# A change to a kernel

A Trainium2 kernel in Tile. Each change is traced through the code before it is run; then its result is given, and at the end why.

## The inputs

From the reference program:

~~~python
D_MODEL = 1024
BATCH = 1
SEQ = 1024
DEPTH = 2
GRID_W = 64
CTX_LEN = 256
BRANCH = 256
MIX_WIDTH = 4 * BRANCH
CONV_K = 3
ATT_HEADS = 4
ATT_KV_HEADS = 2
HEAD_DIM = 64
ROPE_THETA = 10000.0
Q_BLOCK = 128
HG_HEADS = 4
HG_DK = BRANCH // HG_HEADS
HG_DV = BRANCH // HG_HEADS
HG_CHUNK = 64
FN_GROUPS = 4
FN_DIM = BRANCH // FN_GROUPS
EPS = 1e-6
IN_SPLITS = (256, 256, 256, 256,
             256, 128, 128, 256,
             256, 256, 256, 256, 256,
             256, 256)
IN_COLS = 3584
DEPTH_2 = 1
N_ATTN_HEADS = 16
QK_NOPE_DIM = 64
QK_ROPE_DIM = 32
V_HEAD_DIM = 64
Q_LORA_RANK = 384
KV_LORA_RANK = 256
ATTN_SCALE = (QK_NOPE_DIM + QK_ROPE_DIM) ** -0.5
N_SSD_HEADS = 16
SSD_HEAD_DIM = 64
SSD_GROUPS = 2
HEADS_PER_GROUP = N_SSD_HEADS // SSD_GROUPS
SSD_STATE = 128
SSD_CONV = 5
SSD_CHUNK = 128
D_INNER = N_SSD_HEADS * SSD_HEAD_DIM
GN = SSD_GROUPS * SSD_STATE
XBC_WIDTH = D_INNER + 2 * GN
ATTN_WIDTH = N_ATTN_HEADS * V_HEAD_DIM
D_FF = 2816
FFN_CONV = 3
def setup_inputs(seed=0):
    out = dict(first_inputs(seed))
    for name, value in second_inputs(seed + 1).items():
        if name != "x":
            out[name + "_2"] = value
    return out
def setup_inputs(seed=0):
    import zlib
    import numpy as np
    out = dict(_drawn_inputs(seed))
    spreads = {}
    factors = {'ctx': 8.0,
     'c_ctx': 6.066,
     'q_norm_g': 8.0,
     'k_norm_g': 8.0,
     'hgrn_lb': 5.538,
     'hgrn_norm_g': 3.657,
     'ctx_2': 3.024,
     'q_norm_2': 8.0,
     'ssd_conv_b_2': 5.704,
     'ssd_d_2': 7.409,
     'ffn_conv_b_2': 8.0}
    for name, (base, spread) in spreads.items():
        noise = np.random.default_rng([zlib.crc32(name.encode()), seed]).standard_normal(out[name].shape)
        drawn = base * np.exp(spread * noise) if base else spread * noise
        out[name] = __import__('jax').numpy.asarray(drawn.astype(out[name].dtype))
    for name, factor in factors.items():
        out[name] = (out[name] * factor).astype(out[name].dtype)
    return out
~~~

## The kernel

This version passes the check below. Parts that the changes do not touch are left out, as marked.

~~~python
from contextlib import ExitStack
from itertools import chain, cycle
import numpy as np
import concourse.bacc as bacc
import concourse.bass as bass
import concourse.tile as tile
from concourse import mybir
from concourse.bass_utils import run_bass_kernel_spmd
F32 = mybir.dt.float32
F32R = mybir.dt.float32r
I32 = mybir.dt.int32
U32 = mybir.dt.uint32
# ... lines 13 to 15 left out
PSUM = bass.MemoryType.PSUM
DRAM = bass.MemoryType.DRAM
P = 128
T = 1024
TC = 256
TA = T + TC
D = 1024
EPS = 1e-6
LAT = ((0, 512), (512, 512))
CTX = ((T, TC),)
ALL = LAT + CTX
# ... lines 27 to 30 left out
IN_TILES = ("q0 q1 k0 v0 hq0 hq1 ff0 ff1 fb0 fb1 hi0 hi1 fu0 fu1 cc0 cv0 cz0 cb0 cc1 cv1 cz1 cb1 "
            "az0 az1 hz0 hz1 fz0 fz1").split()
IN2_COLS = dict(cq=0, ckv=384, z=672, xs=1696, B=2720, C=2976)
IN2_TILES = ("cq0 cq1 cq2 ckv0 ckv1 kd0 B0 B1 C0 C1 xs0 xs1 xs2 xs3 xs4 xs5 xs6 xs7 z0 z1 z2 z3 z4 z5 z6 z7").split()
# ... lines 35 to 41 left out
                    ("a_log", 1), ("dt_bias", 1)):
        VEC[name] = (at, n)
        at += n
    return at
NVEC = _vec_layout()
def f32(t):
    return t.bitcast(F32)
EB, EH, EL, LOG, TAIL, MX, LAG = 3, 3, 3, (), 2, 4, 1
NP = 2
MM = 0.213
# ... lines 52 to 57 stand in the diff
HO_ORDER = 0, 1, 2, 3, 6, 7, 4, 5
MO = 5, 36
MO_ORDER = [8, 0, 9, 1, 10, 2, 11, 3, 12, 4, 13, 5, 14, 6, 15, 7]
ENG_C = lambda k: (k.V,)
ENG_L = lambda k: (k.V,)
SW = 6.0, 0.4, 1.2, 1.5, 2.0
HG_WAIT = 14.0, 1.0, 3.0, 2.0, 2.0, 3.0
class Kern:
    def __init__(self, tc, ctx):
        self.tc = tc
        self.nc = nc = tc.nc
        self.V, self.G, self.S, self.PE = nc.vector, nc.gpsimd, nc.scalar, nc.tensor
        self.const = ctx.enter_context(tc.tile_pool(name="const", bufs=1))
        self.tp = ctx.enter_context(tc.tile_pool(name="tp", bufs=2))
        self.dram = ctx.enter_context(tc.tile_pool(name="dr", bufs=1, space=DRAM))
        self.ps = ctx.enter_context(tc.tile_pool(name="ps", bufs=2, space=PSUM))
# ... lines 74 to 77 left out
        self.lane, self.owed = iter(()), 0.0
# ... lines 79 to 81 left out
    def setup(self, io):
        V, G, S = self.V, self.G, self.S
# ... lines 84 to 95 left out
        for b in range(2):
            t = self.const.tile([P, 8, 4], F32R, name=f"act{b}")
            for s in range(2):
                a = act[:, 2 * b + s, :].rearrange("p (k o) -> p k o", o=1)
                S.activation(t[:, :, s:s + 1], a, AF.Copy)
                V.tensor_tensor(t[:, :, 2 + s:3 + s], a, f32(t)[:, :, s:s + 1], op=ALU.subtract)
            self.act.append(t)
# ... lines 103 to 109 left out
    def load(self, out, in_):
        self.nc.sync.dma_start(out=out, in_=in_)
    def store(self, out, in_):
        self.nc.sync.dma_start(out=out, in_=in_)
    def psum(self, tag="mm", shape=(P, 512), bufs=None):
        bufs = bufs or {"mm": 3, "t": 3, "o": 2}[tag]
        return self.ps.tile(list(shape), F32, tag=tag, name=tag, bufs=bufs)
    def tmp(self, tag, shape=(P, 512), dt=F32, bufs=2):
        bufs = {"sp": 3, "acc": 1}.get(tag, bufs)
        return self.tp.tile(list(shape), dt, tag=tag, name=tag, bufs=bufs)
    def ctmp(self, pool, tag, shape, bufs):
        return pool.tile(list(shape), F32, tag=tag, name=tag, bufs=bufs)
# ... lines 122 to 125 left out
    def held(self, pool, tag, n):
        return pool.tile([P, n], F32, tag=f"{tag}_{n}", name=tag, bufs=1 if n == TC else 2)
    def evac(self, out, in_, scale=None):
        self.flip ^= 1
        if self.flip:
            self.S.activation(out, in_, AF.Copy, scale=1.0 if scale is None else scale)
# ... lines 132 to 135 left out
    def fill(self, n):
        self.calls += 1
        return next(self.filler, 0.0) if n and self.calls % n == 0 else 0.0
    def dense(self, us):
        self.owed += us
        while self.owed > 0:
            step = next(self.lane, us)
# ... lines 143 to 146 left out
    def dense_to(self, out, names):
        while not all(x in out for x in names.split()):
            next(self.lane)
            self.owed = 0.0
    def weights(self, ap, n, width=P, subs=None, raws=None):
        out = []
        for a in range(0, n, WTILE):
            m = min(WTILE, n - a)
            raw = (raws or self.wp).tile([P, WTILE], F32, tag="wr", name="wr", bufs=14 if raws else 3)[:, :m]
            hi = self.wp.tile([P, WTILE], F32R, tag="wh", name="wh", bufs=6)[:, :m]
            lo = self.wp.tile([P, WTILE], F32R, tag="wl", name="wl", bufs=6)[:, :m]
            self.load(raw, ap[:, a:a + m])
            self.S.activation(hi, raw, AF.Copy)
            (next(subs) if subs else self.G).tensor_tensor(lo, raw, f32(hi), op=ALU.subtract)
            out += [(hi[:, k:k + width], lo[:, k:k + width]) for k in range(0, m, width)]
        return out
    def mm3(self, out, terms):
        n, i = 3 * len(terms), 0
        for (ah, al), (bh, bl) in terms:
            for a, b in ((ah, bh), (ah, bl), (al, bh)):
                self.PE.matmul(out, a, b, start=i == 0, stop=i == n - 1)
                i += 1
    def rsqrt(self, v, n, tag="rs"):
        V = self.V
        i = self.tmp(tag + "i", (P, 32), I32)
# ... lines 172 to 174 left out
        for it in range(3):
            t = self.tmp(tag + "t", (P, 32))
            V.tensor_tensor(t[:, :n], y, y, op=ALU.mult)
            V.scalar_tensor_tensor(t[:, :n], t[:, :n], -0.5, v, op0=ALU.mult, op1=ALU.mult)
            z = self.tmp(tag + "y", (P, 32))
# ... lines 180 to 182 left out
    def rstd(self, sq, n, count, heads=1):
        s = self.psum("t")
        self.rstd_sum(s, sq, n, heads)
# ... lines 186 to 194 left out
    def rstd_spread(self, r, n, heads):
        nt = n // P
# ... lines 197 to 206 left out
    def split(self, hi, lo, x):
        self.S.activation(hi, x, AF.Copy)
        self.V.tensor_tensor(lo, x, f32(hi), op=ALU.subtract)
    def modulation(self, w, act, bias, tiles, out, subs=None, raws=None):
        V, PE = self.V, self.PE
        subs = subs or cycle((V,))
        for j in tiles:
            row = self.psum()[0:4]
            for c in range(4):
                parts = self.weights(w[j // 4, c], 1024, 512, subs, raws)
# ... lines 217 to 233 left out
        self.V.scalar_tensor_tensor(out, scale, 1.0, gb, op0=ALU.add, op1=ALU.mult)
        return out
    def sumsq(self, tiles, n, engine=None):
# ... lines 237 to 256 left out
    def project(self, ws, x, k_tiles, blocks, uses, fill=2, order=None):
        wks = [self.weights(w, k_tiles * P) for w in ws]
        for t0, n in blocks:
# ... lines 260 to 262 left out
            for wk, use in zip(wks, uses):
                ps = self.psum()[:, :n]
# ... lines 265 to 274 left out
    def run_all(self, lane):
        for _ in lane:
            pass
    def silu2(self, out, x, t):
        self.S.activation(t, x, AF.Tanh, scale=0.5)
        self.V.scalar_tensor_tensor(out, t, 1.0, x, op0=ALU.add, op1=ALU.mult)
# ... lines 281 to 286 left out
    def hybrid_in(self, x, layer, w_in, need_ctx, names, out):
        names = names.split()
        while names:
            now = names[:2] if names[0] == "fu0" else names[:1]
            names = names[len(now):]
            blocks = ALL if need_ctx or now[0][:2] in ("k0", "v0", "ff", "fb", "hi") else LAT
# ... lines 293 to 299 left out
    def hybrid_conv_in(self, pool, x, layer, w_in, need_ctx, y):
        V, G, S = self.V, self.G, self.S
        blocks = ALL if need_ctx else LAT
# ... lines 303 to 326 left out
    def gqa_heads(self, pool, src, n, gain):
        V, S = self.V, self.S
# ... lines 329 to 332 left out
        for t0, m in ALL:
# ... lines 334 to 340 left out
        for t0, m in ALL:
# ... lines 342 to 346 left out
            if t0 < T:
                rope = self.ctmp(pool, "rope", (P, 2, 512), 1)
# ... lines 349 to 356 left out
        V = self.V
# ... lines 358 to 364 left out
        V.tensor_reduce(r, m, axis=AX.X, op=ALU.min)
# ... lines 366 to 369 left out
    def weigh(self, pool, out, keys, n, scores, v, beside, pieces):
        V, G, S, PE = self.V, self.G, self.S, self.PE
        o = self.psum("o")[:, :n]
        es, waiting, sent = [], [], []
# ... lines 374 to 378 left out
        done = 0
        for i, j in enumerate(keys):
# ... lines 381 to 390 left out
            waiting.append((v(j), hi, lo))
# ... lines 392 to 399 left out
        for _ in beside or ():
# ... lines 401 to 405 left out
    def weigh_end(self):
# ... lines 407 to 410 left out
        V, S, PE = self.V, self.S, self.PE
        n = o.shape[1]
        nq = n // P
# ... lines 414 to 427 left out
        V, G, S = self.V, self.G, self.S
# ... lines 429 to 439 left out
        V, S = self.V, self.S
# ... lines 441 to 455 left out
    def gqa_queries(self, pool, src, layer, n):
        V, S = self.V, self.S
        x = self.gqa_heads(pool, src, n, self.qg[:, layer:layer + 1])
        qs = []
# ... lines 460 to 466 left out
    def gqa(self, pool, layer, src, need_ctx, y):
        n = TA if need_ctx else T
        self.small = "t"
        kd = self.dram.tile([P, TA], F32, name=f"kr_{layer}")
        self.store(kd, self.gqa_heads(pool, src["k0"], TA, self.vec("k_norm_g", layer, 1)))
        vt = self.gqa_values(pool, src["v0"])
        ks, qs = {}, {}
# ... lines 474 to 484 left out
        def weigh(i, t0, m, h, b, beside, pieces):
            def scores(j):
                s = self.psum("t")[:, :m]
                cs = slice(j * P, (j + 1) * P)
# ... lines 489 to 491 left out
            keys = range(TA // P) if t0 < T else range(T // P, TA // P)
# ... lines 493 to 512 left out
        V, S = self.V, self.S
# ... lines 514 to 527 left out
        V.tensor_tensor(self.lb_diff, self.log_1mlb, self.log_lb, op=ALU.subtract)
    def hgrn_gates(self, pool, src, layer, d, c):
        V, S = self.V, self.S
# ... lines 531 to 534 left out
        S.activation(e, e, AF.Exp, scale=-1.0)
        S.activation(e, e, AF.Ln, bias=1.0)
        V.scalar_tensor_tensor(lf, x, 0.0, e, op0=ALU.min, op1=ALU.subtract)
        V.tensor_tensor(k, lf, x, op=ALU.subtract)
# ... lines 539 to 541 left out
        S.activation(e, lf, AF.Abs, bias=self.lb_diff[:, d, c:c + 1])
        S.activation(k, k, AF.Exp, bias=self.log_1mlb[:, d, c:c + 1])
        S.activation(e, e, AF.Exp, scale=-1.0)
        S.activation(e, e, AF.Ln, bias=1.0)
        V.tensor_scalar(lf, lf, self.log_1mlb[:, d, c:c + 1], self.log_lb[:, d, c:c + 1], op0=ALU.add, op1=ALU.max)
        V.tensor_tensor(lf, lf, e, op=ALU.add)
        return lf, k
    def hgrn(self, pool, layer, src, need_ctx, y):
        V, G, S, PE = self.V, self.G, self.S, self.PE
# ... lines 551 to 565 left out
        for c in range(2):
# ... lines 567 to 575 left out
            keys, cums, ends = [], [], []
            for d, nm in ((0, "ff"), (1, "fb")):
# ... lines 578 to 596 left out
                for (t0, n), kt in zip(ALL, kts):
                    self.dense(HG_WAIT[1])
                    t = self.psum("t")
                    for j in range(n // P):
                        cs, ks = slice(j * P, (j + 1) * P), slice(t0 + j * P, t0 + (j + 1) * P)
# ... lines 602 to 620 left out
    def hgrn_block(self, pool, layer, c, t0, n, src, vt, state, mask, cum, key, y):
        V, G, S, PE = self.V, self.G, self.S, self.PE
# ... lines 623 to 631 left out
        def operands(lv):
# ... lines 633 to 642 left out
            qv, kv = halves(qh, b), halves(kh, b)
# ... lines 644 to 655 left out
        for lv in range(len(HG_LEVELS) + 1):
# ... lines 657 to 660 left out
            for h in range(2):
                r = slice(64 * h, 64 * h + 64)
                s = self.psum("t")
                for j in range(m):
                    cs = slice(j * P, (j + 1) * P)
# ... lines 666 to 672 left out
        qd = []
# ... lines 674 to 680 left out
        for j in range(m):
            cs = slice(j * P, (j + 1) * P)
# ... lines 683 to 689 left out
        sq = temp()
        S.activation(sq, os_, AF.Square, scale=0.5)
# ... lines 692 to 699 left out
    def fourier(self, pool, src, t0, n, chan, alt, pos, y):
        V, G, S, PE = self.V, self.G, self.S, self.PE
# ... lines 702 to 716 left out
        nt = nh // P
# ... lines 718 to 733 left out
        for c in range(2):
            cs = slice(c * P, (c + 1) * P)
# ... lines 736 to 764 left out
    def hybrid_out(self, pool, layer, y, src, w_out, h_old, gate, t0, n, beside):
        V, G, S = self.V, self.G, self.S
        s = int(t0 >= T)
        hs, ls = {}, {}
# ... lines 769 to 806 left out
    def hybrid_mix(self, layer, io, x, need_ctx, inputs, close_x):
        def pool_of(name, side="left"):
            return self.tc.tile_pool(name=f"{name}{layer}", bufs=1, side=side, reuse_waits="tile")
        w = io["w_in"][layer]
        y = [self.dram.tile([P, TA], F32, name=f"y{layer}_{k}") for k in range(8)]
        src = {}
# ... lines 813 to 845 left out
    def first_block(self, io):
        tc, V = self.tc, self.V
        def pool_x(name):
            ctx = ExitStack()
            return ctx.enter_context(tc.tile_pool(name=name, bufs=1, side="right", reuse_waits="tile")), ctx
# ... lines 851 to 855 left out
        def inputs():
            with tc.tile_pool(name="start", bufs=6, side="left", reuse_waits="tile") as sp:
                first = self.modulation(io["w_mod"][0], self.act[0], self.vec("b_mod", 0, 24), (8, 12, 0, 4), mod[0],
                                        cycle((V, self.G, V)), sp)
                def load(t0, n):
                    s = int(t0 >= T)
                    out = []
                    for k in range(8):
                        out.append(sp.tile([P, n], F32, name=f"h{t0}_{k}", bufs=1))
                        self.load(out[-1], h[s][k * P:(k + 1) * P, t0 - s * T:t0 - s * T + n])
                    return out
                next(first)
                next(first)
                next(first)
                tiles = load(*LAT[0])
                sums = self.sumsq(tiles, 512)
                self.run_all(first)
                gain = self.gain(mod[0][:, 8:16], self.vec("norm_g", 0, 8), "gain0")
                for t0, n in ALL:
                    s = int(t0 >= T)
                    if t0:
                        tiles = load(t0, n)
                        sums = self.sumsq(tiles, n)
                        yield 5.0
                    yield from self.normed(xp, tiles, sums, t0, n, [gain[:, k, s:s + 1] for k in range(8)],
                                           [mod[0][:, k, s:s + 1] for k in range(8)], x)
        self.filler = chain(
# ... lines 883 to 885 left out
        y, src = self.hybrid_mix(0, io, x, True, inputs(), xctx.close)
# ... lines 887 to 890 left out
        def inputs1(y, src, xp, x):
            with tc.tile_pool(name="out0", bufs=1, side="left", reuse_waits="tile") as pool:
                more = iter(())
                for t0, n in ALL:
                    s = int(t0 >= T)
                    ts, sums = self.hybrid_out(pool, 0, y, src, io["w_out"][0], h, mod[0][:, 16:24], t0, n, more)
                    if s == 0:
                        for m, t in enumerate(ts):
                            self.store(h1[0][m * P:(m + 1) * P, t0:t0 + n], t)
                    more = self.normed(xp, ts, sums, t0, n, [gain1[:, k, s:s + 1] for k in range(8)],
                                       [mod[1][:, k, s:s + 1] for k in range(8)], x)
                yield 5.0
                yield from more
        y, src = self.hybrid_mix(1, io, x, False, inputs1(y, src, xp, x), xctx.close)
        self.rp = self.rows.enter_context(tc.tile_pool(name="rows", bufs=1, side="right", reuse_waits="tile"))
# ... lines 906 to 910 left out
        def normed2(pool, ts, sums, t0, n):
# ... lines 912 to 914 left out
            yield 3.0
            r = self.rstd_spread(r, n, 1)
            sums = self.tmp("sp")[:, :n]
            for k, t in enumerate(ts):
                V.scalar_tensor_tensor(t, t, self.vec("final_g", k, 1), r, op0=ALU.mult, op1=ALU.mult)
                self.store(x1[k * P:(k + 1) * P, t0:t0 + n], t)
                self.add_square(sums, t, k == 0)
            yield 14.0
            yield from self.normed(xp, ts, sums, t0, n, [gain[:, k, 0:1] for k in range(8)],
                                   [mod2[:, k, 0:1] for k in range(8)], x)
        def inputs2(y, src):
            with tc.tile_pool(name="out1", bufs=1, side="left", reuse_waits="tile") as pool:
                def context():
                    ts, sums = [], self.tmp("sp")[:, :TC]
                    for k in range(8):
                        if k % 2 == 0:
                            t = pool.tile([P, 512], F32, tag="h", name="h", bufs=10)
                        ts.append(t[:, k % 2 * TC:k % 2 * TC + TC])
                        self.load(ts[-1], io["ctx2T"][k * P:(k + 1) * P])
                        self.add_square(sums, ts[-1], k == 0)
                    yield
                    yield from self.normed(cp, ts, sums, T, TC, [gain[:, k, 1:2] for k in range(8)],
                                           [mod2[:, k, 1:2] for k in range(8)], x)
                more = context()
                for t0, n in LAT:
                    ts, sums = self.hybrid_out(pool, 1, y, src, io["w_out"][1], h1, mod[1][:, 16:24], t0, n, more)
                    more = normed2(pool, ts, sums, t0, n)
                yield 5.0
                yield from more
        return x, x1, mod2, inputs2(y, src), xctx, cctx
    def second_in(self, x, w_in, names, blocks, out, done, engines):
        V, G, S = self.V, self.G, self.S
        engines = cycle(engines)
        for name in names.split():
# ... lines 949 to 951 left out
            if name not in out:
                out[name] = self.dram.tile([P, TA], F32, name=f"s2_{name}")
            if kind not in ("xs", "B", "C"):
                yield from self.project([w], x, 8, blocks, [self.spill(out[name])], 1)
                done[name] = True
                continue
            n_all = sum(n for _, n in blocks)
            first = blocks[0][0]
# ... lines 960 to 962 left out
            yield from self.project([w], x, 8, blocks,
                                    [lambda t0, n, ps: self.evac(u[:, 2 + t0 - first:2 + t0 - first + n], ps)], 1)
            j = {"xs": 0, "B": 8, "C": 10}[kind] + i
            cw, b = self.ssd_half[:, 5 * j:5 * j + 5], self.ssd_half[:, 60 + j:61 + j]
            for t0, n in blocks:
                s0 = t0 - first
                c = self.tmp("sp")
                t = c[:, n:] if n == TC else self.tmp("sp")
                c = c[:, :n]
                E = next(engines)
# ... lines 973 to 978 left out
                self.store(out[name][:, t0:t0 + n], t)
            done[name] = True
    def normed_store(self, temp, src, blocks, gain, out):
        for t0, n in blocks:
            ts = []
            for x in src:
                t = temp()[:, :n]
                self.load(t, x[:, t0:t0 + n])
                ts.append(t)
            self.dense(4.0)
            s = self.psum("t")
            self.rstd_sum(s, self.sumsq(ts, n), n, 1)
            r = self.rstd_root(s, n // P, len(src) * P)
            self.dense(4.0)
            r = self.rstd_spread(r, n, 1)
            for k, t in enumerate(ts):
                self.V.scalar_tensor_tensor(t, t, gain[:, k:k + 1], r, op0=ALU.mult, op1=ALU.mult)
                self.store(out[k][:, t0:t0 + n], t)
    def parts(self, pool, src, blocks):
        out = {}
        for t0, n in blocks:
            hs, ls = [], []
            for k, x in enumerate(src):
                t = self.ctmp(pool, "np", (P, 512), 3)[:, :n]
                self.load(t, x[:, t0:t0 + n])
                hs.append(pool.tile([P, n], F32R, name=f"np{t0}_{k}"))
                ls.append(pool.tile([P, n], F32R, name=f"nq{t0}_{k}"))
                self.split(hs[-1], ls[-1], t)
            out[t0] = hs, ls
        return out
# ... lines 1009 to 1090 stand in the diff
            G.memset(f32(qt[h])[zero], 0.0)
            G.memset(f32(kt[h])[zero], 0.0)
            G.memset(f32(kt[h])[MLA_TOP[h], 0], 1.0)
        def operands(p, h):
            self.dense_to(done, f"q{p} q{8 + p // 2} k{p}")
            if p == 0:
                G.dma_start(out=kt[h][MLA_ROT[h]], in_=krd)
            G.dma_start(out=qt[h][32 * h:32 * h + 96], in_=qd[2 * p + h])
# ... lines 1099 to 1105 stand in the diff
            def scores(a, c):
                c0, w = ALL[c]
                s = self.psum()[:, :w]
                PE.matmul(s, qt[h][:, 0, t0 + a * P:t0 + (a + 1) * P], kt[h][:, 0, c0:c0 + w])
                return s
            return self.put_max(qt[h][MLA_TOP[h], 1, t0:t0 + m], m // P, [w for _, w in ALL], scores)
        def weigh(p, h, t0, m, beside):
            def scores(j):
                s = self.psum("t")[:, :m]
                kh, kl = (kt[h][:, a, j * P:(j + 1) * P] for a in range(2))
                qh, ql = (qt[h][:, a, t0:t0 + m] for a in range(2))
                PE.matmul(s, kh, qh, start=True, stop=False)
                PE.matmul(s, kh, ql, start=False, stop=False)
                PE.matmul(s, kl, qh, start=False, stop=True)
                return s
            a, v = (2 * p + h) % 4, vt[p // 2]
            self.weigh(pool, y[p][64 * h:64 * h + 64, t0:t0 + m], range(nk), m, scores, lambda j: v[:, j, a], beside, 12)
        operands(0, 0)
        vt, last = {0: values(0)}, None
        operands(0, 1)
# ... lines 1126 to 1132 stand in the diff
                    now = maxima(p, h, t0, m)
                    if last:
                        weigh(*last, now)
                    else:
                        for _ in now:
                            self.dense(ML[0])
                        self.dense(ML[1])
                    last = p, h, t0, m
                    if t0 == 0 and p + h:
                        nxt = 2 * p + h + 1
                        if nxt < 16:
                            operands(nxt // 2, nxt % 2)
                        if nxt % 4 == 2 and nxt // 4 < 3:
                            vt[nxt // 4 + 1] = values(nxt // 4 + 1)
        weigh(*last, None)
    def ssd_steps(self, pool, src):
        V, G, S, PE = self.V, self.G, self.S, self.PE
        nc_ = TA // P
        r, f, b = slice(64, 128), slice(64, 96), slice(96, 128)
        zt = pool.tile([P, nc_, 2, 2, 16], F32, name="zt")
        et = pool.tile([P, nc_, 2, 16], F32, name="et")
        cs = pool.tile([P, T], F32R, name="cs")
# ... lines 1155 to 1162 left out
        for t0, n in CTX + LAT:
            m, c0 = n // P, t0 // P
            x, e, dt, cum, w = (temp()[:, :n] for _ in range(5))
            def chunked(t):
                return t[r].rearrange("p (c s) -> p c s", s=P)
            self.load(x[r], src["kd0"][r, t0:t0 + n])
# ... lines 1169 to 1176 left out
            if t0 < T:
                hi = temp(F32R)
                S.activation(hi[r, :n], cum[r], AF.Copy)
                S.activation(cs[0:64, t0:t0 + n], cum[r], AF.Copy)
                V.tensor_tensor(cs[r, t0:t0 + n], cum[r], f32(hi)[r, :n], op=ALU.subtract)
            ends = self.tmp("ends", (P, 4))[:, :m]
            for q, last in ((f, P - 1), (b, 0)):
                V.tensor_copy(ends[q], cum[q].rearrange("p (c s) -> p c s", s=P)[:, :, last])
            V.tensor_tensor(chunked(w), ends[r].rearrange("p (c o) -> p c o", o=1).to_broadcast([64, m, P]), chunked(cum),
                            op=ALU.subtract)
# ... lines 1187 to 1190 left out
            V.tensor_tensor(e[r], e[r], cum[r], op=ALU.subtract)
# ... lines 1192 to 1205 left out
        return zt, et, cs, temp
    def ssd(self, pool, src, done, steps, g, sums, y):
        V, G, S, PE = self.V, self.G, self.S, self.PE
        nc_, nl = TA // P, T // P
        zt, et, cs, temp = steps
        hs = slice(8 * g, 8 * g + 8)
# ... lines 1212 to 1220 left out
        for t0, n in CTX + LAT[::-1]:
# ... lines 1222 to 1224 left out
            if t0 < T:
                t = self.psum("t")
                for j in range(m):
                    c = slice(j * P, (j + 1) * P)
# ... lines 1229 to 1234 left out
            xf = [temp() for _ in range(4)]
            for k in range(4):
                self.load(xf[k][:, :n], src[f"xs{4 * g + k}"][:, t0:t0 + n])
            for j in range(m):
# ... lines 1239 to 1244 left out
                self.store(xtok[c0 + j], u)
        enter, state = {}, {}
        def step(d, c, first):
# ... lines 1248 to 1250 left out
            V.tensor_tensor(heads(xt), heads(xt), per_head(zt[:, c, 1, d, hs]), op=ALU.mult)
# ... lines 1252 to 1256 left out
            else:
                V.tensor_tensor(heads(s), heads(state[d]), per_head(et[:, c, d, hs]), op=ALU.mult)
# ... lines 1259 to 1266 left out
        for half, (t0, n) in enumerate(LAT):
# ... lines 1268 to 1273 left out
            for p in range(4 * g, 4 * g + 4):
                def weights(head):
                    ed = []
                    for d in range(2):
                        row = 32 * d + head
                        s = self.psum("t")
                        PE.matmul(s, self.sel[:, row:row + 1].to_broadcast([P, P]), cs[:, t0:t0 + n],
                                  start=True, stop=False)
                        PE.matmul(s.rearrange("p (c s) -> p c s", s=P), self.identr,
                                  self.neg[:, d:d + 1].to_broadcast([P, 4, P]), start=False, stop=True)
                        e = temp()
                        for j in range(4):
                            S.activation(e[:, j * P:(j + 1) * P], s[:, j * P:(j + 1) * P], AF.Exp,
                                         bias=zt[:, c0 + j, 0, d, head:head + 1])
                        ed.append(e)
                    V.tensor_tensor(ed[0], ed[0], ed[1], op=ALU.add)
                    V.tensor_tensor(ed[0], ed[0], cb[:, c0:c0 + 4].rearrange("p c s -> p (c s)"), op=ALU.mult)
                    return ed[0]
                def values(h, e):
                    k = (2 * p + h - 8 * g) * 64
                    for j in range(4):
                        PE.matmul(od[64 * h:64 * h + 64, j * P:(j + 1) * P], xt[j][:, k:k + 64], e[:, j * P:(j + 1) * P])
# ... lines 1296 to 1342 left out
        V, G, S = self.V, self.G, self.S
# ... lines 1344 to 1368 left out
        V, G, S = self.V, self.G, self.S
# ... lines 1370 to 1382 left out
    def mixer_out(self, y, early, close, r_ssd, w_out, blocks, beside):
        with ExitStack() as ctx:
            xp = ctx.enter_context(self.tc.tile_pool(name="mo_x", bufs=1, side="left", reuse_waits="tile"))
            for (t0, n, _, raw, acc), more in zip(blocks, beside):
                cuts = (0, n) if n <= 512 else (0, n // 2, n)
                x = early + self.mixer_parts(xp, y, r_ssd, t0, n, MO_ORDER[len(early):])
                for m in range(8):
                    wk = self.weights(w_out[m, 0], 1024) + self.weights(w_out[m, 1], 1024)
                    for c0, c1 in zip(cuts, cuts[1:]):
                        ps = self.psum()[:, :c1 - c0]
# ... lines 1393 to 1402 left out
    def add_square(self, acc, x, first):
        q = acc if first else self.tmp("sq")[:, :x.shape[1]]
# ... lines 1405 to 1407 left out
    def mixer_end(self, x_old, block, gain):
        t0, n, x_new, raw, acc = block
        V, G = self.V, self.G
        pieces = [(a, min(a + 384, n)) for a in range(0, n, 384)]
        def roots(sums):
            out = []
            for a, b in pieces:
                s = self.psum("t")
                self.rstd_sum(s, sums[:, a:b], b - a, 1)
                out.append(self.rstd_root(s, (b - a) // P, D))
            return out
        rs = roots(acc)
        yield
        for (a, b), r in zip(pieces, rs):
            r = self.rstd_spread(r, b - a, 1)
            for m in range(8):
                t, o = self.tmp("nt")[:, :b - a], self.tmp("sp")[:, :b - a]
# ... lines 1425 to 1428 left out
                self.store(x_new[m * P:(m + 1) * P, a:b], t)
                self.add_square(acc[:, a:b], t, m == 0)
            yield
        yield
        rs = roots(acc)
        yield
        for (a, b), r in zip(pieces, rs):
            V.tensor_copy(acc[:, a:b], self.rstd_spread(r, b - a, 1))
    def ffn_in(self, pool, half, blocks, pre_gain, shift):
        V, S = self.V, self.S
        t0 = 510 * half
        xs = []
        for k in range(8):
# ... lines 1442 to 1444 left out
            for p0, p1, x, r in self.of_blocks(blocks, t0, t0 + 514):
# ... lines 1446 to 1449 left out
            V.scalar_tensor_tensor(b, t, shift[k], f32(a), op0=ALU.add, op1=ALU.subtract)
            xs.append((a, b))
        return xs
    def of_blocks(self, blocks, t0, t1):
        for b0, n, x, _, r in blocks:
            a, b = max(t0, b0), min(t1, b0 + n)
            if a < b:
                yield a, b, x[:, a - b0:b - b0], r[:, a - b0:b - b0]
    def feed_forward(self, xp, xs, blocks, w_up, w_down, pre_gain, shift, post_gain, out, more):
        V, G, S, PE = self.V, self.G, self.S, self.PE
        with ExitStack() as ctx:
            hp = ctx.enter_context(self.tc.tile_pool(name="ff_h", bufs=1, side="left", reuse_waits="tile"))
            for half in range(2):
                hs = []
                for m in range(22):
                    wg = self.weights(w_up[m, 0], 1024)
                    wv = self.weights(w_up[m, 1], 1024)
                    def up(ps, w, c0, c1):
                        self.mm3(ps[:, :c1 - c0], [(w[k], (xs[k][0][:, c0:c1], xs[k][1][:, c0:c1])) for k in range(8)])
# ... lines 1469 to 1471 left out
                    up(v, wv, 2 * half, 2 * half + 512)
                    gs = xp.tile([P, 516], F32, tag="gs", name="gs", bufs=2)
                    G.memset(gs[:, 515 * half:515 * half + 1], 0.0)
                    S.activation(gs[:, 1:259], g1[:, :258], AF.Copy)
                    S.activation(gs[:, 259:515], g2[:, :256], AF.Copy)
                    o = 2 * half
                    w, b = self.vec("ffn_conv_w", 3 * m, 3), self.vec("ffn_conv_b", m, 1)
                    c = self.ctmp(xp, "fc", (P, 514), 3)[:, :512]
# ... lines 1480 to 1486 left out
                    self.split(hi, lo, c)
                    hs.append((hi, lo))
                    next(more, None)
                if half == 0:
                    xs = self.ffn_in(xp, 1, blocks, pre_gain, shift)
                else:
                    res = [f32(xp.tile([P, 514], F32R, tag="fx", name="res", bufs=16))[:, :512] for _ in range(8)]
                fs = []
                acc = self.tmp("acc")
                for m in range(8):
                    ps = self.psum()
                    self.mm3(ps, list(zip(self.weights(w_down[m], 22 * P), hs)))
                    f = hp.tile([P, 512], F32, tag="ff", name="ff", bufs=8)
                    self.evac(f, ps)
                    self.add_square(acc, f, m == 0)
                    fs.append(f)
                r = self.rstd(acc, 512, D)
                for m, f in enumerate(fs):
                    o = res[m] if half else self.tmp(("nt", "sp")[m % 2])
                    for p0, p1, x, _ in self.of_blocks(blocks, 512 * half, 512 * half + 512):
# ... lines 1507 to 1509 left out
                    self.store(out[m * P:(m + 1) * P, 512 * half:512 * half + 512], o)
    def weight_pool(self, bufs):
        ctx = ExitStack()
        self.wp = ctx.enter_context(self.tc.tile_pool(name="wp", bufs=bufs, side="left", reuse_waits="tile"))
        return ctx
    def second_block(self, io, x, x1, mod, inputs, xctx, cctx, out):
        tc, V, G, S = self.tc, self.V, self.G, self.S
        src = {}
# ... lines 1518 to 1520 left out
        with tc.tile_pool(name="conv2c", bufs=1, side="right", reuse_waits="tile") as self.cpool:
            self.lane = self.second_in(x, w_in, "kd0 ckv0 ckv1 B0 B1 xs0 xs1 xs2 xs3 xs4 xs5 xs6 xs7", CTX, src, {},
                                       ENG_C(self))
            for us in inputs:
                self.dense(us)
            self.run_all(self.lane)
        cctx.close()
        with tc.tile_pool(name="ssd", bufs=1, side="left", reuse_waits="tile") as pool:
            done = {}
            qd = [self.dram.tile([96, 2, T], F32, name=f"qd{h}") for h in range(16)]
# ... lines 1531 to 1547 stand in the diff
        mo = ExitStack()
        def before_last():
            for t0, n in LAT:
                V.tensor_copy(r_ssd[:, t0:t0 + n], self.rstd(r_ssd[:, t0:t0 + n], n, D))
            rx = self.rows.enter_context(tc.tile_pool(name="rx", bufs=1, side="right", reuse_waits="tile"))
            for t0, n in ((0, 640), (640, 384)):
                blocks.append((t0, n, self.dram.tile([D, n], F32, name=f"x2_{t0}"),
                               self.dram.tile([D, n], F32, name=f"raw_{t0}"), rx.tile([P, n], F32, name=f"r_x{t0}")))
# ... lines 1556 to 1562 stand in the diff
            V.tensor_tensor(t, mod[:, 8 * chunk:8 * chunk + 8, 0], g, op=ALU.mult)
            return t
        g2, g5 = gated(2, self.vec("mix_post"), "g2"), gated(5, self.vec("ffn_post"), "g5")
        pre = self.gain(mod[:, 32:40], self.vec("ffn_pre"), "gainf")[:, :, 0]
        shift = [mod[:, 24 + k, 0:1] for k in range(8)]
        xs = []
        with ExitStack() as ctx:
            def first():
                yield from self.mixer_end(x1, blocks[0], g2)
                self.xp = ctx.enter_context(tc.tile_pool(name="ff_x", bufs=1, side="right", reuse_waits="tile"))
                xs.extend(self.ffn_in(self.xp, 0, blocks, pre, shift))
            self.mixer_out(y, early, mo.close, r_ssd, io["w_out_2"], blocks, (iter(()), first()))
            self.feed_forward(self.xp, xs, blocks, io["w_up"], io["w_down"], pre, shift, g5, out,
                              self.mixer_end(x1, blocks[1], g2))
    def run(self, io, out):
        self.io = io
        self.setup(io)
        with ExitStack() as self.rows, self.weight_pool(3):
# ... lines 1581 to 1590 left out
def _constants():
# ... lines 1592 to 1617 left out
    for g in range(2):
        s = slice(64 * g, 64 * g + 64)
# ... lines 1620 to 1625 left out
        return np.concatenate([np.cos(a), np.sin(a)], axis=1).astype(f32_).reshape(-1, P, n)
# ... lines 1627 to 1632 left out
    c["rope2"] = np.stack([np.tile(np.cos(ang), (4, 1)), np.tile(np.sin(ang) * sign, (4, 1))], axis=1).astype(f32_)
# ... lines 1634 to 1637 left out
def _pack_second(a):
# ... lines 1639 to 1642 left out
    kr, f, b = w[:, 640:672], w[:, 3232:3248], w[:, 3248:3264]
    kd = np.concatenate([kr, kr, f, f, b, b], axis=1)
    tiles = []
    for n in IN2_TILES:
        kind = n.rstrip("0123456789")
        i = int(n[len(kind):])
        tiles.append(_tiles(kd if kind == "kd" else w[:, IN2_COLS[kind] + i * P:IN2_COLS[kind] + (i + 1) * P])[0])
    o["w_in_2"] = np.stack(tiles)
    q = a["w_q_up_2"][0].reshape(384, 16, 96)
    o["w_q_up"] = np.concatenate([_tiles(np.ascontiguousarray(q[:, :, :64]).reshape(384, 1024)),
                                  _tiles(np.ascontiguousarray(q[:, :, 64:]).reshape(384, 512))])
    kv = a["w_kv_up_2"][0].reshape(256, 16, 128)
    o["w_k_up"] = _tiles(np.ascontiguousarray(kv[:, :, :64]).reshape(256, 1024))
    o["w_v_up"] = _tiles(np.ascontiguousarray(kv[:, :, 64:]).reshape(256, 1024), width=256)
# ... lines 1657 to 1662 left out
def _pack_first(a):
    o = {}
    o["xT"] = np.ascontiguousarray(a["x"][0].T)
    o["ctxT"] = np.ascontiguousarray(a["ctx"][0].T)
# ... lines 1667 to 1671 left out
def _vecs(a):
# ... lines 1673 to 1680 left out
    rows = lambda d: np.concatenate([pairs(d), pairs(d)])
    v.update({
# ... lines 1683 to 1689 left out
        "ffn_conv_b": _cols(a["ffn_conv_b_2"]), "a_log": rows(a["ssd_a_log_2"][0]), "dt_bias": rows(a["ssd_dt_bias_2"][0]),
# ... lines 1691 to 1701 left out
    io = {n: nc.dram_tensor(n, x.shape, mybir.dt.from_np(x.dtype), kind="ExternalInput").ap()
          for n, x in arrays.items()}
# ... lines 1704 to 1708 left out
~~~

## The check

Each version is built for the chip and then run in the instruction-level simulator with its race detector on. The run must end, and the outputs must be finite and agree with the reference within bounds. A version can fail by a data race, a semaphore race, a deadlock, NaN or inf, wrong values, a read of memory that it has not written, or a refusal by the build. The simulator fills memory that was never written with NaN and refuses most reads of bytes that still belong to an earlier tile. Tile gives a tile its slot at its first write; tiles of one tag take their slots in the order in which the code first writes them, while other ready work may be reordered; a deadlock over slots is found when the kernel is built.

## Change 1, to the kernel above

~~~diff
--- before.py
+++ after.py
@@ -52,6 +52,7 @@
 GD, GX, HW, FO_WAIT = 0.4, 2, 5, 1.5
 TINY = 1e-37
 ML = 1.0, 5.0
+QP = 2
 MLA_ROT, MLA_TOP = (slice(64, 96), slice(32, 64)), (slice(96, 97), slice(0, 1))
 NA = 1, 4, 6
 HO = 1, 3, 5, 7
@@ -1009,82 +1010,88 @@
     def split_scaled(self, out, x, scale=1.0):
         self.S.activation(out[:, 0], x, AF.Copy, scale=scale)
         self.V.scalar_tensor_tensor(out[:, 1], x, scale, f32(out)[:, 0], op0=ALU.mult, op1=ALU.subtract)
-    def mla_queries(self, pool, src, w_q, qd, done):
-        V = self.V
-        rope2 = pool.tile([P, 2, T], F32, name="rope2")
-        self.load(rope2, self.io["rope2"])
-        x = self.parts(pool, src, LAT)
-        for m in (0, 8, 1, 9, 2, 3, 4, 10, 5, 6, 11, 7):
+    def mla_operands(self, pool, src, io, kv, done):
+        V, S = self.V, self.S
+        qd, kd, krd, vd = kv
+        w_q, w_k, w_v = io["w_q_up"], io["w_k_up"], io["w_v_up"]
+        def two():
+            return pool.tile([P, 2, 512], F32R, tag="qp", name="qp", bufs=QP)
+        def rotate(t, n, t0, rows=slice(0, P)):
+            rope = pool.tile([P, 2, 512], F32, tag="rope2", name="rope2")
+            self.load(rope[rows], self.io["rope2"][rows, :, t0:t0 + 512])
+            s = self.tmp("nt")[rows, :n]
+            V.stream_shuffle(s, t, [j ^ 8 for j in range(32)])
+            V.tensor_tensor(s, s, rope[rows, 1], op=ALU.mult)
+            V.tensor_tensor(t, t, rope[rows, 0], op=ALU.mult)
+            V.tensor_tensor(t, t, s, op=ALU.add)
+        xq = self.parts(pool, src["cq"], LAT)
+        for t0, n in ALL:
+            kr = self.tmp("sq")[0:32, :n]
+            self.load(kr, src["kd0"][0:32, t0:t0 + n])
+            if t0 < T:
+                rotate(kr, n, t0, slice(0, 32))
+            q = two()[0:32, :, :n]
+            self.split(q[:, 0], q[:, 1], kr)
+            self.store(krd[:, :, t0:t0 + n], f32(q))
+        x = self.parts(pool, src["ckv"], ALL)
+        def queries(m):
             wk = self.weights(w_q[m], 384)
             for t0, n in LAT:
                 ps = self.psum()
-                self.mm3(ps, [(wk[k], (x[t0][0][k], x[t0][1][k])) for k in range(3)])
+                self.mm3(ps, [(wk[k], (xq[t0][0][k], xq[t0][1][k])) for k in range(3)])
                 yield 9 * MM
-                q = pool.tile([P, 2, 512], F32R, tag="qp", name="qp", bufs=2)
+                q = two()
                 if m < 8:
                     self.split_scaled(q, ps, float(96 ** -0.5))
                     for h in range(2):
                         self.store(qd[2 * m + h][32 * h:32 * h + 64, :, t0:t0 + n], f32(q)[64 * h:64 * h + 64])
                     continue
-                t = self.ctmp(pool, "qt", (P, 512), 2)
+                t = self.tmp("sq")
                 self.evac(t, ps, float(96 ** -0.5))
-                s = self.ctmp(pool, "qs", (P, 512), 2)
-                V.stream_shuffle(s, t, [j ^ 8 for j in range(32)])
-                V.tensor_tensor(s, s, rope2[:, 1, t0:t0 + n], op=ALU.mult)
-                V.tensor_tensor(t, t, rope2[:, 0, t0:t0 + n], op=ALU.mult)
-                V.tensor_tensor(t, t, s, op=ALU.add)
+                rotate(t, n, t0)
                 self.split(q[:, 0], q[:, 1], t)
                 for i in range(4):
                     r = 64 if i % 2 == 0 else 0
                     self.store(qd[4 * (m - 8) + i][r:r + 32, :, t0:t0 + n], f32(q)[32 * i:32 * i + 32])
             done[f"q{m}"] = True
-    def mla_keys(self, pool, src, w_k, w_v, kd, krd, vd, done):
-        V, S = self.V, self.S
-        for t0, n in ALL:
-            kr, tab, s = (self.tmp(x) for x in ("nt", "sq", "sp"))
-            kr = kr[0:32, :n]
-            self.load(kr, src["kd0"][0:32, t0:t0 + n])
-            if t0 < T:
-                tb2 = self.tmp("sp")
-                self.load(tab[0:32], self.io["rope2"][0:32, 0, t0:t0 + n])
-                self.load(tb2[0:32], self.io["rope2"][0:32, 1, t0:t0 + n])
-                V.stream_shuffle(s[0:32], kr, [j ^ 8 for j in range(32)])
-                V.tensor_tensor(s[0:32], s[0:32], tb2[0:32], op=ALU.mult)
-                V.tensor_tensor(kr, kr, tab[0:32], op=ALU.mult)
-                V.tensor_tensor(kr, kr, s[0:32], op=ALU.add)
-            q = pool.tile([32, 2, 512], F32R, tag="krp", name="krp")[:, :, :n]
-            self.split(q[:, 0], q[:, 1], kr)
-            self.store(krd[:, :, t0:t0 + n], f32(q))
-        x = self.parts(pool, src["ckv"], ALL)
-        for p in range(8):
-            if p % 2 == 0:
-                g = p // 2
-                wv = self.weights(w_v[g], 512, 256)
-                for j in range(TA // P):
-                    t0, n = next(b for b in ALL if b[0] <= j * P < b[0] + b[1])
-                    cs = slice(j * P - t0, j * P - t0 + P)
-                    ps = self.psum()[:, :256]
-                    self.mm3(ps, [((x[t0][0][k][:, cs], x[t0][1][k][:, cs]), wv[k]) for k in range(2)])
-                    yield 3 * MM
-                    v = pool.tile([P, 4, P], F32R, tag="vp", name="vp", bufs=2)
-                    pv = ps.rearrange("p (h d) -> p h d", d=64)
-                    S.activation(v[:, :, 0:64], pv, AF.Copy)
-                    V.tensor_tensor(v[:, :, 64:P], pv, f32(v)[:, :, 0:64], op=ALU.subtract)
-                    self.store(vd[g][:, j], f32(v).rearrange("p h d -> p (h d)"))
-                done[f"v{g}"] = True
+        def keys(p):
             wk = self.weights(w_k[p], 256)
             for t0, n in ALL:
                 ps = self.psum()[:, :n]
                 self.mm3(ps, [(wk[k], (x[t0][0][k], x[t0][1][k])) for k in range(2)])
                 yield 6 * MM * n / 512
-                q = pool.tile([P, 2, 512], F32R, tag="kp", name="kp", bufs=2)[:, :, :n]
+                q = two()[:, :, :n]
                 self.split(q[:, 0], q[:, 1], ps)
                 self.store(kd[p][:, :, t0:t0 + n], f32(q))
             done[f"k{p}"] = True
-    def mla(self, pool, kv, done, before_last, y):
+        def values(g):
+            wv = self.weights(w_v[g], 512, 256)
+            for j in range(0, TA // P, 2):
+                q = two()
+                for i in range(2):
+                    t0, n = next(b for b in ALL if b[0] <= (j + i) * P < b[0] + b[1])
+                    cs = slice((j + i) * P - t0, (j + i) * P - t0 + P)
+                    ps = self.psum()[:, :256]
+                    self.mm3(ps, [((x[t0][0][k][:, cs], x[t0][1][k][:, cs]), wv[k]) for k in range(2)])
+                    yield 3 * MM
+                    v = q[:, i].rearrange("p (h d) -> p h d", d=P)
+                    pv = ps.rearrange("p (h d) -> p h d", d=64)
+                    S.activation(v[:, :, 0:64], pv, AF.Copy)
+                    V.tensor_tensor(v[:, :, 64:P], pv, f32(v)[:, :, 0:64], op=ALU.subtract)
+                self.store(vd[g][:, j:j + 2], f32(q))
+            done[f"v{g}"] = True
+        yield from chain(queries(0), queries(8), keys(0), values(0))
+        for p in range(1, 8):
+            yield from queries(p)
+            yield from keys(p)
+            if p % 2:
+                if p < 7:
+                    yield from queries(8 + (p + 1) // 2)
+                    yield from values((p + 1) // 2)
+    def mla(self, pool, more, kv, done, before_last, y):
         G, PE = self.G, self.PE
         qd, kd, krd, vd = kv
-        nk = TA // P
+        nk, pools = TA // P, [pool]
         qt = [pool.tile([P, 2, T], F32R, name=f"q{h}") for h in range(2)]
         kt = [pool.tile([P, 2, TA], F32R, name=f"k{h}") for h in range(2)]
         for h, zero in enumerate((slice(96, 128), slice(0, 32))):
@@ -1099,7 +1106,10 @@
             G.dma_start(out=kt[h][64 * h:64 * h + 64], in_=kd[p][64 * h:64 * h + 64])
         def values(g):
             self.dense_to(done, f"v{g}")
-            v = pool.tile([P, nk, 4, P], F32R, tag="v", name="v", bufs=2)
+            if g == 1:
+                self.run_all(self.lane)
+                pools.append(more())
+            v = pools[g % 2].tile([P, nk, 4, P], F32R, tag="v", name="v")
             G.dma_start(out=v.rearrange("p j h d -> p j (h d)"), in_=vd[g])
             return v
         def maxima(p, h, t0, m):
@@ -1126,7 +1136,6 @@
         self.small = "mm"
         for p in range(8):
             if p == 7:
-                self.run_all(self.lane)
                 before_last()
             for h in range(2):
                 for t0, m in LAT:
@@ -1531,17 +1540,13 @@
             kd = [self.dram.tile([P, 2, TA], F32, name=f"kd{p}") for p in range(8)]
             krd = self.dram.tile([32, 2, TA], F32, name="krd")
             vd = [self.dram.tile([P, TA // P, 512], F32, name=f"vd{g}") for g in range(4)]
-            def right(name):
-                return tc.tile_pool(name=name, bufs=1, side="right", reuse_waits="tile")
             def lane():
                 with tc.tile_pool(name="conv2", bufs=1, side="left", reuse_waits="tile") as self.cpool:
                     yield from self.second_in(x, w_in, "kd0 B0 C0 xs0 xs1 xs2 xs3 z0 z1 z2 z3 cq0 cq1 cq2 ckv0 ckv1 "
                                               "B1 C1 xs4 xs5 xs6 xs7 z4 z5 z6 z7", LAT, src, done, ENG_L(self))
                 xctx.close()
-                with right("mq") as q:
-                    yield from self.mla_queries(q, src["cq"], io["w_q_up"], qd, done)
-                with right("mkv") as q:
-                    yield from self.mla_keys(q, src, io["w_k_up"], io["w_v_up"], kd, krd, vd, done)
+                with tc.tile_pool(name="mq", bufs=1, side="right", reuse_waits="tile") as q:
+                    yield from self.mla_operands(q, src, io, (qd, kd, krd, vd), done)
             self.lane = lane()
             self.ssd_all(pool, io, src, done, r_ssd, y)
         blocks, early = [], []
@@ -1556,7 +1561,9 @@
             self.early = mo.enter_context(tc.tile_pool(name="mo_p", bufs=1, side="right", reuse_waits="tile"))
             early.extend(self.mixer_parts(self.early, y, r_ssd, 0, 640, MO_ORDER[:3]))
         with tc.tile_pool(name="mla", bufs=1, side="left", reuse_waits="tile") as pool:
-            self.mla(pool, (qd, kd, krd, vd), done, before_last, y)
+            with ExitStack() as ctx:
+                self.mla(pool, lambda: ctx.enter_context(tc.tile_pool(name="mla2", bufs=1, side="left", reuse_waits="tile")),
+                         (qd, kd, krd, vd), done, before_last, y)
         self.weigh_end()
         def gated(chunk, g, name):
             t = self.const.tile([P, 8], F32, name=name)
~~~

### Trace

1. The hunks, in order.
 - `QP = 2` is added.
 - `mla_queries` and `mla_keys` become one generator, `mla_operands`. It has one staging tag `qp` ([P,2,512] F32R, QP slots) and `rotate` with tag `rope2` plus `tmp("nt")`. `tmp("sq")` replaces `qt`, `qs` and the old `kr`. `parts` is called twice on one pool: `src["cq"]` over LAT, then `src["ckv"]` over ALL.
 - The order becomes queries(0), queries(8), keys(0), values(0), then interleaved for p = 1..7. `values` now stores two token blocks at once.
 - `mla` gains `more`. The `v` tiles go to `pools[g % 2]` with one slot each, and `run_all` moves from p == 7 to g == 1.
 - `lane` opens one right pool, `mq`, instead of `mq` then `mkv`.
 - `mla2` is opened on the left through an ExitStack.

2. Names and order of `done`. `operands(p, h)` asks for `q{p} q{8 + p // 2} k{p}`. The prologue supplies q0, q8, k0, v0. p=1 supplies q1, k1, q9, v1; p=3 supplies q10, v2; p=5 supplies q11, v3; p=7 supplies q7, k7. Every name is produced once. Could `dense_to` exhaust the lane and raise? `values(1)` waits for v1 and then drains with `run_all`, so later waits find everything in `done`.

3. Shapes in `values`. j runs 0, 2, 4, 6, 8. At j=8 blocks 8 and 9 lie in (1024, 256), with columns 0..127 and 128..255. `q[:, i]` is 512 wide and becomes [P,4,128]; halves 0:64 and 64:128 are both written for each i before the store. `vd[g][:, j:j+2]` is [P,2,512], equal to `f32(q)`. All of it is written, so no stale bytes are stored.

4. `rotate`. For kr, rows 0:32 are used by `rope`, `s` and `t` alike, so the Vector inputs start in one quadrant. The load takes `[rows, :, t0:t0 + 512]` for t0 = 0 and 512 only, guarded by `t0 < T` or LAT. `rope2` has one slot, freed after the second multiply. `t`, `s` and `rope` are not held over a yield, so those tags make no cycle within the lane. The CTX pass skips rotation, and `q` is cut to [0:32, :, :256], matching `krd[:, :, 1024:1280]`.

5. The `qp` slots. `queries` and `keys` take the tile after their yield. `values` writes it across yields, but only the lane uses this tag and it is sequential. Each tile is freed by its store, so two slots suffice.

6. The v slots. g=0 and g=2 share the slot in `mla`; g=1 and g=3 share the one in `mla2`. `values(2)` is called at 2p+h = 5, where weighing has moved on to `vt[1]`. `values(3)` is called at 2p+h = 9, where `vt[2]` is in use. That is the same lifetime as the former `bufs=2`.

7. Pool nesting. `run_all` closes `mq` before `more()` opens `mla2`, and the ExitStack closes `mla2` before `mla`. At p == 7 `before_last` opens right pools with `mq` long gone. For space, the overlap of `mla` and the second operand pool was 77824 + 43008 bytes (q, k, v plus `mkv`). It is now 57344 + 63488 with all `parts` tiles counted apart: 120832 both times. During ssd, `mq` is 8 KiB larger than before; the full total rests on lines left out.

8. The two `parts` calls. The body writes `hs.append(pool.tile([P, n], F32R, name=f"np{t0}_{k}"))` and likewise `nq{t0}_{k}`, with no tag and no bufs. The first call, on `cq` (three tiles) over LAT, makes np0_0, np0_1, np0_2, np512_0, np512_1, np512_2 and the `nq` twins. The second, on `ckv` (two tiles) over ALL, makes np0_0, np0_1, np512_0, np512_1, np1024_0, np1024_1 and twins. Before the change these lived in `mq` and `mkv`; now both sets come from `q`, opened as `name="mq", bufs=1`. Do they share slots?

9. A tile without `tag=` or `offset=` takes its name as tag, and tiles of one tag that give no bufs of their own share the pool's `bufs` slots. The code agrees that such a tag is not one common tag for the call site: `hs` tiles for k = 0, 1, 2 live together in a one-slot pool, so the varying name must separate them. Elsewhere tiles meant to live together also carry distinct names (`q{h}`, `k{h}`, `h{t0}_{k}`). So np0_0 of `ckv` contends for the single slot of np0_0 of `cq`.

10. Run it. `xq = self.parts(pool, src["cq"], LAT)` writes np0_0 first. The krd loop follows, then `x = self.parts(pool, src["ckv"], ALL)`, whose `self.split(hs[-1], ls[-1], t)` first writes the second np0_0. That write needs the slot, which frees only after the last reader of the first np0_0. The last readers are the matmuls `(xq[t0][0][k], xq[t0][1][k])` in `queries(0)` through `queries(7)` and `queries(8..11)`, all later in code.

11. Could those readers run ahead and free it? Other ready work may be reordered, but `queries(1)` to `queries(7)` come after `keys(0)` and `values(0)`. Those multiply by `x`, whose tiles wait for the slot. The weight tags `wh`/`wl` have six slots, filled in code order: `keys(0)` takes a tile whose matmuls cannot run, and a few tiles later (`values(0)`, `queries(1)`, `keys(1)`...) all six hold or queue behind stuck ones. The `mm` PSUM tag, with three slots taken in order, stops likewise at the blocked key products. So the late `queries` cannot finish, and the slot is never released: a cycle. Eight names collide (np/nq, t0 = 0 and 512, k = 0 and 1).

12. Remaining places. `src["ckv"]` is now read before the queries instead of after them; where its normalised tiles are stored is left out, so nothing follows from it. `krd` is stored before q0 is done, hence before the Pool DMA that copies it.

13. Weighing. The forecast is that the build finds a slot deadlock on the `np`/`nq` tiles, certain in every schedule if a name serves as the default tag, which step 9 supports. It precedes any numeric result. The remaining doubt is that an untagged repeat of a name might get its own slot; then the riskiest point would be the earlier read of `src["ckv"]`.

Verdict before the run: it deadlocks (chance of passing: 13 in 100).

### Result

The version deadlocked.

~~~text
DeadlockException: Deadlock detected!
Tile sp_31617 (needed by I-31619, InstDMACopy from kernel.py::112) is waiting for a slot of tag 'sp' (without tag= or offset=, a tile's tag is its name) of pool 'tp' (bufs=3); all of that tag's slots are held by sp_31589, sp_31597, sp_31607.
Tile np_22123 (needed by I-22124, InstDMACopy from kernel.py::112) is waiting for a slot of tag 'np' (without tag= or offset=, a tile's tag is its name) of pool 'mq' (bufs=3); all of that tag's slots are held by np_22105, np_22111, np_22117.
Tile np0_0_22107 (needed by I-22109, InstActivation from kernel.py::209) is waiting for a slot of tag 'np0_0' (without tag= or offset=, a tile's tag is its name) of pool 'mq' (bufs=1); all of that tag's slots are held by np0_0_22039.
Tile np0_1_22113 (needed by I-22115, InstActivation from kernel.py::209) is waiting for a slot of tag 'np0_1' (without tag= or offset=, a tile's tag is its name) of pool 'mq' (bufs=1); all of that tag's slots are held by np0_1_22045.
Tile np512_0_22119 (needed by I-22121, InstActivation from kernel.py::209) is waiting for a slot of tag 'np512_0' (without tag= or offset=, a tile's tag is its name) of pool 'mq' (bufs=1); all of that tag's slots are held by np512_0_22057.
Tile wh_23059 (needed by I-23062, InstActivation from kernel.py::160) is waiting for a slot of tag 'wh' (without tag= or offset=, a tile's tag is its name) of pool 'wp' (bufs=6); all of that tag's slots are held by wh_22323, wh_22428, wh_22636, wh_22738, wh_22824, wh_22932.
Tile rope2_22918 (needed by I-22919, InstDMACopy from kernel.py::112) is waiting for a slot of tag 'rope2' (without tag= or offset=, a tile's tag is its name) of pool 'mq' (bufs=1); all of that tag's slots are held by rope2_22886.
Tile wr_23321 (needed by I-23324, InstDMACopy from kernel.py::112) is waiting for a slot of tag 'wr' (without tag= or offset=, a tile's tag is its name) of pool 'wp' (bufs=3); all of that tag's slots are held by wr_23058, wr_23108, wr_23147.
[cut]
~~~

## Trying a fix

Steps 8 to 11 found it: np0_0_22107, np0_1_22113 and np512_0_22119, first written by the split at line 209 for `ckv`, wait in `mq` (bufs=1) for np0_0_22039, np0_1_22045 and np512_0_22057 of `cq`. Distinct names supply the missing slots. The message is cut.

~~~diff
--- before.py
+++ after.py
@@ -996,5 +996,5 @@
                 self.V.scalar_tensor_tensor(t, t, gain[:, k:k + 1], r, op0=ALU.mult, op1=ALU.mult)
                 self.store(out[k][:, t0:t0 + n], t)
-    def parts(self, pool, src, blocks):
+    def parts(self, pool, src, blocks, key=""):
         out = {}
         for t0, n in blocks:
@@ -1003,6 +1003,6 @@
                 t = self.ctmp(pool, "np", (P, 512), 3)[:, :n]
                 self.load(t, x[:, t0:t0 + n])
-                hs.append(pool.tile([P, n], F32R, name=f"np{t0}_{k}"))
-                ls.append(pool.tile([P, n], F32R, name=f"nq{t0}_{k}"))
+                hs.append(pool.tile([P, n], F32R, name=f"np{key}{t0}_{k}"))
+                ls.append(pool.tile([P, n], F32R, name=f"nq{key}{t0}_{k}"))
                 self.split(hs[-1], ls[-1], t)
             out[t0] = hs, ls
@@ -1034,5 +1034,5 @@
             self.split(q[:, 0], q[:, 1], kr)
             self.store(krd[:, :, t0:t0 + n], f32(q))
-        x = self.parts(pool, src["ckv"], ALL)
+        x = self.parts(pool, src["ckv"], ALL, "kv")
         def queries(m):
             wk = self.weights(w_q[m], 384)
~~~

The `ckv` tiles get names such as npkv0_0 and no longer wait for the `cq` readers, so the splits, the `np` staging tiles and the weights behind them proceed. Eight tiles of 2048 bytes stop sharing, which brings `mq` from 47104 to the 63488 bytes of step 7. During ssd that is 8192 above the old pool, and the total there rests on left-out lines. The earlier `ckv` read is the other risk; a pass is more likely than not. Chance of passing: 77 in 100.

The patched version passed the check.

The pass confirms that distinct names end every wait in the message, and that the larger `mq` and the early `ckv` read do no harm under the check; the patched version was not run on a chip. It cures the fault for the check, adds no order and keeps the whole change. It gives up only space: 16384 bytes over the shared names. No other printed line calls `parts`.

## Why change 1 failed

Without `tag=` or `offset=`, a tile's tag is its name, as the message itself states, and where the tiles give no `bufs=` of their own, the pool's `bufs` slots serve all tiles of that tag. With one slot, as here, a second tile of a name therefore waits for the last reader of the first, and that reader stands behind work that needs the second. Before the change the separate pools `mq` and `mkv` kept the equal names apart.

On a chip. The build stops while the instructions are being ordered, so no program exists and nothing reaches a chip.

The trace in hindsight. The forecast was right, and steps 8 to 11 decided it. One detail of step 1 is false: `tmp("sq")` replaces `qt`, while `qs` is replaced by the `tmp("nt")` in `rotate`; nothing in the forecast rests on it. Recounted: eight shared names, and 77824 + 43008 and 57344 + 63488 both give 120832 bytes. Step 11's claim about the `mm` PSUM tag does not appear in the part of the message that is printed. The message settles step 13's doubt: a repeated name does not get its own slot. The patched version keeps the early read of `src["ckv"]` from step 12 and the larger `mq` of step 7, so neither stops it. Step 7's full total and step 12's storing of the normalised tiles rested on left-out lines.

To carry over. When two pools are merged or a helper is called twice on one pool, list the names of its untagged tiles: equal names share one tag's slots. Where they outnumber those slots, check whether the first set's last reader must come after work that needs the second set.
